# A change to a kernel

A Trainium2 kernel in raw Bass. Each change is traced through the code before it is run; then its result is given, and at the end why.

## The inputs

From the reference program:

~~~python
D_MODEL = 1024
BATCH = 1
SEQ = 512
DEPTH = 1
GDN_HEADS = 8
GDN_HEAD_DIM = 128
GDN_WIDTH = GDN_HEADS * GDN_HEAD_DIM
GDN_CHUNK = 64
CONV_K = 5
DIL_GROUPS = ((128, 1), (512, 4), (2048, 16))
DIL_N_GROUPS = 3
DIL_HEADS_PER_GROUP = 4
DIL_HEADS = DIL_N_GROUPS * DIL_HEADS_PER_GROUP
DIL_HEAD_DIM = 128
DIL_WIDTH = DIL_HEADS * DIL_HEAD_DIM
DIL_OUT_WIDTH = DIL_HEADS_PER_GROUP * DIL_HEAD_DIM
DIL_BLOCK = 64
REL_BUCKETS = 32
REL_MAX_DIST = 1024
D_FF = 4 * D_MODEL
EPS = 1e-6
NEG = -1e30
C_QA = 0
C_KA = C_QA + GDN_WIDTH
C_VA = C_KA + GDN_WIDTH
C_ZA = C_VA + GDN_WIDTH
C_AF = C_ZA + GDN_WIDTH
C_AB = C_AF + GDN_HEADS
C_BF = C_AB + GDN_HEADS
C_BB = C_BF + GDN_HEADS
C_QB = C_BB + GDN_HEADS
C_KB = C_QB + DIL_WIDTH
C_VB = C_KB + DIL_WIDTH
C_GA = C_VB + DIL_WIDTH
C_GB = C_GA + D_MODEL
IN_COLS = C_GB + D_MODEL
GRID_W = 64
HEAD_DIM = 64
RWKV_HEADS = 8
RWKV_WIDTH = RWKV_HEADS * HEAD_DIM
DECAY_RANK = 64
ICLR_RANK = 64
GATE_RANK = 128
NA_HEADS = 8
N_GROUPS = 4
def setup_inputs(seed=0):
    out = dict(first_inputs(seed))
    for name, value in second_inputs(seed + 1).items():
        if name != "x":
            out[name + "_2"] = value
    return out
def setup_inputs(seed=0):
    import zlib
    import numpy as np
    out = dict(_drawn_inputs(seed))
    spreads = {}
    factors = {'norm1_g_2': 5.305,
     'w_up_f_2': 3.574,
     'w_up_b_2': 3.596,
     'k_a_2': 2.777,
     'lnx_g_2': 64.0,
     'lnx_b_2': 64.0,
     'q_gain_2': 25.886,
     'k_gain_2': 27.119,
     'rpb_2': 31.662,
     'b_gate_2': 25.955,
     'norm2_g_2': 11.932,
     'b_router_group_2': 64.0,
     'b_router_expert_2': 28.2,
     'k_k_2': 7.341}
    for name, (base, spread) in spreads.items():
        noise = np.random.default_rng([zlib.crc32(name.encode()), seed]).standard_normal(out[name].shape)
        drawn = base * np.exp(spread * noise) if base else spread * noise
        out[name] = __import__('jax').numpy.asarray(drawn.astype(out[name].dtype))
    for name, factor in factors.items():
        out[name] = (out[name] * factor).astype(out[name].dtype)
    return out
~~~

## The kernel

This version passes the check below. Parts that the changes do not touch are left out, as marked.

~~~python
import math
from contextlib import ExitStack, contextmanager
from collections import namedtuple
import numpy as np
import concourse.bass as bass
from concourse import mybir
F32 = mybir.dt.float32
F32R = mybir.dt.float32r
ALU = mybir.AluOpType
ACT = mybir.ActivationFunctionType
AX = mybir.AxisListType.X
U32 = mybir.dt.uint32
ds = bass.ds
P = 128
T = 512
NT = T // P
D = 1024
KT = D // P
# ... lines 19 to 31 left out
RW = 512
R_LORA = 3 * RW
N_Q, N_K, N_V = 1920, 2432, 2944
N_GA, N_GB = 3456, 4480
# ... lines 36 to 98 left out
def bcast_rows(row, n, width, parts=P):
# ... lines 100 to 123 left out
        self.used.append(self.nc.alloc_semaphore(name=f"{self.name}_{name}"))
        return self.used[-1]
    def sems(self, name, n):
        return [self.sem(f"{name}{i}") for i in range(n)]
    def sb(self, name, shape, dt=F32):
        return self.ctx.enter_context(self.nc.sbuf_tensor(f"{self.name}_{name}", shape, dt))
    def banks(self, n=8):
        return [self.ctx.enter_context(self.nc.psum_tensor(f"{self.name}_bank{i}", [P, 512], F32)) for i in range(n)]
    def block(self):
        return self.ctx.enter_context(self.nc.Block())
# ... lines 134 to 140 left out
def norm_phase(nc, G, name, gain, first=None, gains=None, parts=None, early=()):
# ... lines 142 to 148 left out
        bank = ph.banks()
        block = ph.block()
        done = 1 if gains is not None else 0
# ... lines 152 to 241 left out
        def _(pe):
            if first is not None:
                pe.wait_ge(s.const_in, 16)
            for t in range(NT):
                pe.wait_ge(s.h_ready, t + 1)
                turn_rows(pe, bank[2 * t:2 * t + 2], h[:, t, :], G.c("ident"), s.turned)
# ... lines 248 to 258 left out
        w_in_sem = ph.sems("w_in", 2)
        hh = ph.sb("hh", [P, KT, T], F32R)
        hl = ph.sb("hl", [P, KT, T], F32R)
# ... lines 262 to 264 left out
        bias = ph.sb("bias", [P, DHG, LINES, P])
# ... lines 266 to 271 left out
        bank = ph.banks()
        block = ph.block()
        LW = LINE + 1
        obT = G.obT[:].rearrange("p h (l s) -> p h l s", s=SIG)
# ... lines 276 to 281 left out
        cols = [(C_QB, C_KB)[m % 2] + (m // 2) * DHG * P if m < 6 else C_VB + (m - 6) * DHG * P for m in range(W9)]
        order = (0, 1, 6, 2, 3, 4, 7, 5, 8)
# ... lines 284 to 519 left out
def products(pe, bank, left, right, pairs, start=True, stop=True):
    for n, (l, r) in enumerate(pairs):
        pe.matmul(bank, left(0, l), right(0, r), start=(start and n == 0), stop=False)
        pe.matmul(bank, left(0, l), right(1, r), start=False, stop=False)
        ins = pe.matmul(bank, left(1, l), right(0, r), start=False, stop=(stop and n == len(pairs) - 1))
    return ins
# ... lines 526 to 528 left out
    xr = G.X[:].rearrange("p a b -> p (a b)")
    return xr[:, 0:256].rearrange("p (k c) -> p k c", k=KT), [xr[:, a:a + D].rearrange("p (k c) -> p k c", k=KT) for a in (2 * D, 3 * D)]
def gdn_phase(nc, G, w_in, dt_row, alog_row, convw, norm_col, hh, hl, gc_dram, nt_dram, inv_dram, early, gate_cols, gates_dram, logits_back):
    with Phase(nc, "gdn", "small h_h h_l ab abs_ sc1 sc2 sc3 gd cum cums expd gt turned gts gc_out gcb hi lo proj conv sq vs zs "
# ... lines 533 to 560 left out
        gst = ph.sb("gst", [P, T])
# ... lines 562 to 567 left out
        bank = ph.banks()
        block = ph.block()
        xr, yr, hr = (a.rearrange("p a b -> p (a b)") for a in (G.X[:], G.Y[:], G.hT[:]))
# ... lines 571 to 578 left out
        units = 2 * KT - 2
        nblocks = 4 * GH + units
# ... lines 581 to 585 left out
        cols = (None, C_KA, C_QA, C_VA, C_ZA)
# ... lines 587 to 605 left out
        def emptied(r):
            g, b = place_of(r)
            if b == 0:
                return s.gs, unit_of(r) + 1
            return (s.zs, g + 1) if b == 4 else (s.conv, 3 * g + b)
# ... lines 611 to 633 left out
            def store(u):
                sp.wait_ge(s.gs, u + 1)
                sp.dma_start(gates_dram[u // 2, :, u % 2, :], gst[:]).then_inc(s.gate_out, 16)
# ... lines 637 to 708 left out
            def lower(r):
                if r < nblocks:
                    pool.wait_ge(s.hi, r + 1)
                    pool.tensor_tensor(ws[:, r % 2, 1], raw[r], ws[:, r % 2, 0], ALU.subtract).then_inc(s.lo, 1)
# ... lines 713 to 976 left out
            def higher(r):
                if r < nblocks:
                    act.wait_ge(w_ready[r % 2], 16 * (r // 2) + 16)
                    if r >= 2:
                        act.wait_ge(s.proj, r - 1)
                    act.activation(ws[:, r % 2, 0], raw[r], ACT.Copy).then_inc(s.hi, 1)
# ... lines 983 to 993 left out
            def gate(u):
                r = block_of(u)
                act.wait_ge(s.proj, r + 1)
                if u:
                    act.wait_ge(s.gate_out, 16 * u)
                act.activation(gst[:], bank[r % 2][:, :], ACT.Copy).then_inc(s.gs, 1)
# ... lines 1000 to 1100 left out
        def _(dve):
# ... lines 1102 to 1215 left out
            for p in periods:
# ... lines 1217 to 1257 left out
                if i is not None:
                    take_yz(i, 2)
# ... lines 1260 to 1269 stand in the diff
        wbs = ph.sb("wbs", [P, 2, 2, kb, P], F32R)
# ... lines 1271 to 1276 stand in the diff
        hh, hl = parts
        xr = G.X[:].rearrange("p a b -> p (a b)")
        wb = xr[:, wb_room * D:wb_room * D + 2 * kb * P].rearrange("p (j k c) -> p j k c", j=2, k=kb)
        branch = [G.oaT[:, k, :] for k in range(ka)] + [G.obT[:, k, :] for k in range(kb)]
        @block.sync
        def _(sp):
# ... lines 1283 to 1293 left out
            def load_logits(q):
                if q < 2:
                    sp.sem_inc(sg_ready[q], 16)
                else:
                    sp.wait_ge(s.mixed, q - 1)
                    sp.dma_start(sg[:, q % 2], gates_dram[q]).then_inc(sg_ready[q % 2], 16)
            load_logits(0)
            load_logits(1)
# ... lines 1302 to 1307 stand in the diff
                if q < last:
                    load_logits(q)
            sp.wait_ge(s.b_l, KT)
# ... lines 1311 to 1352 left out
        def _(act):
            def high_a(q):
                act.wait_ge(a_ready[q % 2], 16 * (q // 2) + 16)
                if q >= 2:
                    act.wait_ge(s.a_mm, q - 1)
                act.activation(was[:, q % 2, 0], wa[q % 2], ACT.Copy).then_inc(s.a_h, 1)
            def high_b(q):
                act.wait_ge(b_ready[q % 2], 16 * (q // 2) + 16)
                if q >= 2:
                    act.wait_ge(s.b_mm, q - 1)
                act.activation(wbs[:, q % 2, 0], wb[:, q % 2], ACT.Copy).then_inc(s.b_h, 1)
            def split(k):
                act.activation(oh[:, k, :], branch[k], ACT.Copy).then_inc(s.o_h, 1)
# ... lines 1366 to 1387 stand in the diff
            high_b(1)
            sigmoids(1)
# ... lines 1390 to 1394 left out
        def _(dve):
# ... lines 1396 to 1400 left out
            for q in range(KT):
                j = q % 2
                dve.wait_ge(s.sig, q + 1)
                for n, done in enumerate((s.a_mm, s.b_mm)):
                    if q == last:
# ... lines 1406 to 1597 stand in the diff
    with Phase(nc, name, "w_h w_l m_h m_l done bsq mean broot gain_in x_ready xsq xroot h_ready turned parted up_in up_h up_l "
               "rows_out route_in logits chain") as ph:
# ... lines 1600 to 1604 left out
        bank = ph.banks()
        block = ph.block()
# ... lines 1607 to 1740 left out
        def _(pool):
            for k in range(KT):
                pool.wait_ge(s.w_h, k + 1)
                pool.tensor_tensor(ws[:, k, 1], wr[:, out_room[k % 4], :], ws[:, k, 0], ALU.subtract).then_inc(s.w_l, 1)
            if first_up is not None:
                pool.wait_ge(s.up_h, 1)
                pool.tensor_tensor(ms[:, :, 1, 0:DE], first_up[0][:], ms[:, :, 0, 0:DE], ALU.subtract)
# ... lines 1748 to 1828 left out
        bank = ph.banks()
        block = ph.block()
# ... lines 1831 to 2021 left out
        bank = ph.banks(3)
        block = ph.block()
        @block.sync
        def _(sp):
            for q in range(2):
                load_experts(sp, weights, q, q)
# ... lines 2028 to 2042 left out
        def _(act):
            act.wait_ge(s.dif, 1)
            act.activation(w4[:, 1], w4[:, 1], ACT.Exp).then_inc(s.e1, 1)
            act.wait_ge(s.dif, 2)
            act.activation(c1[:, 6], c1[:, 6], ACT.Exp).then_inc(s.e2, 1)
# ... lines 2048 to 2145 left out
        wgu, wd, g_ready, u_ready, dn_ready = weights[3:]
        h_in, y_out = (ph.sems(n, 2) for n in ("h_in", "y_out"))
        bank = ph.banks()
        block = ph.block()
        hT, Y = G.hT[:].rearrange("p k t -> p (k t)"), G.Y[:].rearrange("p t d -> p (t d)")
# ... lines 2151 to 2155 left out
        order = [0, 1, 2] + [n for m in range(6) for n in (NEXP // 2 + m, 3 + 2 * m, 4 + 2 * m)]
# ... lines 2157 to 2191 left out
        def _(pool):
            for q in range(PAIRS):
                j = q % 2
                if q >= 2:
                    pool.wait_ge(s.turned, 2 * (q - 1))
                pool.indirect_dma_start(hg[:, j, :], None, rows_dram, bass.IndirectOffsetOnAxis(rows[:, pair_of[q]:pair_of[q] + 1], 0)
                                        ).then_inc(h_in[j], 16)
# ... lines 2199 to 2322 left out
        yg = ph.sb("yg", [P, 2 * NT, D])
        block = ph.block()
        @block.gpsimd
        def _(pool):
            for m in range(2 * NT):
                pool.indirect_dma_start(yg[:, m, :], None, y_dram, bass.IndirectOffsetOnAxis(place[:, m // 2, m % 2:m % 2 + 1], 0)
                                        ).then_inc(got[m], 16)
# ... lines 2330 to 2341 left out
        def _(sp):
            for t in range(NT):
                sp.wait_ge(s.sum, t + 1)
                sp.dma_start(out[0, t * P:(t + 1) * P, :], G.X[:, t, :]).then_inc(s.out, 16)
            sp.wait_ge(s.out, 16 * NT)
def grid_attention_phase(nc, G, w_in, rpb, gains, hh, hl, x_dram, early):
    PAIR, UNITS = 4, 8
    with Phase(nc, "na", "toep small hi lo proj copied sqd ssq lnd rn qk vtr vtok masked logits taken negmax expd "
# ... lines 2350 to 2354 left out
        bias = ph.sb("bias", [P, 8, 14, 64])
# ... lines 2356 to 2364 left out
        bank = ph.banks()
        block = ph.block()
# ... lines 2367 to 2369 left out
        cols = (N_Q, N_K, N_V)
# ... lines 2371 to 2400 left out
        def _(pool):
            for r in range(last):
                pool.wait_ge(s.hi, r + 1)
                pool.tensor_tensor(ws[:, r % 2, 1], wr[:, r % 2], ws[:, r % 2, 0], ALU.subtract).then_inc(s.lo, 1)
# ... lines 2405 to 2489 left out
            def higher(r):
                if r < last:
                    act.wait_ge(w_ready[r % 2], 16 * (r // 2) + 16)
                    if r >= 2:
                        act.wait_ge(s.proj, r - 1)
                    act.activation(ws[:, r % 2, 0], wr[:, r % 2], ACT.Copy).then_inc(s.hi, 1)
# ... lines 2496 to 2561 left out
        def _(dve):
# ... lines 2563 to 2614 left out
            for i in range(PAIR):
                for m in range(UNITS):
# ... lines 2617 to 2623 left out
                    if m == 3 and i + 1 < PAIR:
                        unit_q(i + 1)
# ... lines 2626 to 2636 stand in the diff
        mu = ph.sb("mu", [P, 4, 9])
# ... lines 2638 to 2654 left out
        vb = ph.sb("vb", [P, T])
# ... lines 2656 to 2661 left out
        blk = ph.sb("blk", [64, HB, HB])
# ... lines 2663 to 2669 stand in the diff
        GA = xr[:, 0:2048].rearrange("p (e d n c) -> p e d n c", e=2, d=2, n=NT)
        NN = xr[:, 2048:4096].rearrange("p (d e n c) -> p d e n c", d=2, e=2, n=NT)
# ... lines 2672 to 2680 left out
        AN, CT, BT, CN = range(4)
        A_, R_ = range(2)
        incl, strict = (G.c("le"), G.c("ge")), (G.c("lt"), G.c("gt"))
        wv = w_in.rearrange("(k p) c -> p k c", p=P)
        raw = [hr[:, q * D:q * D + D].rearrange("p (k c) -> p k c", k=KT) for q in range(2)]
        nt_rows = nt_dram.rearrange("(b r) (j i) -> b j r i", b=NBLK, j=HB)
# ... lines 2687 to 2695 stand in the diff
            return a.rearrange("p n c -> p (n c)")
        def wide(bank_):
            return bank_[:, :].rearrange("p (n c) -> p n c", n=NT)
        def hd(e):
            return slice(HR * e, HR * e + HR)
# ... lines 2701 to 2709 stand in the diff
            if q < LORA:
                return mul[:, q, t:t + 1]
            j = (q - LORA) % 3
            return mu[:, (q - LORA) // 3, 3 * j + t:3 * j + t + 1]
# ... lines 2714 to 2717 left out
        def _(sp):
            def load(q):
                if q < 2:
                    sp.sem_inc(s.w_in, 16)
                elif q < nblocks:
# ... lines 2723 to 2728 stand in the diff
            for dst, src in ((mul[:], A.mu_lora), (mu[:], A.mu_rkv), (par[:], A.rw_par), (a0[:], A.a0), (gup[:], A.g_up[0]),
# ... lines 2730 to 2744 stand in the diff
                        src = NN[c0].rearrange("p d e n c -> p (d e n) c")
                        sp.dma_start(nt_rows[(b % 2) * 4 + b // 2], src[:, :, c0]).then_inc(s.nt_out, 16)
# ... lines 2747 to 2759 left out
                    for b in range(NBLK):
# ... lines 2761 to 2774 stand in the diff
            def lower(q):
                if q < nblocks:
                    pool.wait_ge(s.hi, q + 1)
                    pool.tensor_tensor(ws[:, q % 2, 1], raw[q] if q < 2 else wr[:], ws[:, q % 2, 0], ALU.subtract).then_inc(s.lo, 1)
# ... lines 2779 to 2789 left out
            def solve(g):
# ... lines 2791 to 2803 left out
                pool.tensor_copy(XX[:, 1], X.rearrange("q i j -> q j i")).then_inc(s.sub, 1)
                c.clear()
            for q in range(6):
# ... lines 2807 to 2829 stand in the diff
                    pool.wait_ge(s.kd, g + 1)
# ... lines 2831 to 2842 left out
        def _(pe):
            todo = []
            def fill(n):
                for _ in range(n):
                    if not todo:
                        return
# ... lines 2849 to 2860 stand in the diff
                                   [(k, k)], start=(k == 0), stop=(k == KT - 1))
                    if k == KT - 1:
                        ins.then_inc(s.proj, 1)
# ... lines 2864 to 2926 left out
            def gram_n(g, m):
# ... lines 2928 to 2933 stand in the diff
                    pe.wait_ge(s.shift, LORA + 3 * g + 3)
# ... lines 2935 to 3037 left out
            for o in range(16):
                up(o)
# ... lines 3040 to 3050 stand in the diff
                    fill(5 if g is not None else 3)
# ... lines 3052 to 3134 left out
        def _(act):
            def higher(q):
                if q < nblocks:
                    act.wait_ge(s.w_in, 16 * q + 16)
                    if q >= 2:
# ... lines 3140 to 3150 stand in the diff
                if r % 2 == 0:
                    act.activation(ft[:, b, d, R_], bank[7][:, :], ACT.Exp)
                    act.activation(Kz[:, d], bank[7][:, :], ACT.Exp, scale=-1.0).then_inc(s.ex, 1)
# ... lines 3154 to 3160 left out
            def root(g):
# ... lines 3162 to 3164 left out
                act.activation(rn[:], rn[:], ACT.Exp, scale=-0.5).then_inc(s.rn, 1)
            def rates(g):
                act.wait_ge(s.af, 8)
# ... lines 3168 to 3175 stand in the diff
                if t == 0 and g == 0:
                    act.wait_ge(s.spill, 32)
                if t == 2:
                    act.activation(vz[:, 0:HR], bank[(g + t) % 2][:, 0:HR], ACT.Copy)
                dst = (tk[:, 0, 0], tk[:, 1, 0], vtok[:], tk[:, 0, 1], tk[:, 1, 1], RV[:, 0], RV[:, 1])[t]
                act.activation(dst, src, ACT.Copy).then_inc(s.tok, 1)
            higher(0)
# ... lines 3183 to 3210 left out
            higher(7)
# ... lines 3212 to 3226 stand in the diff
                    rates(g)
# ... lines 3228 to 3247 stand in the diff
                    act.activation(ysb[:], bank[6][:, :], ACT.Copy).then_inc(s.yc, 1)
                if g is not None:
                    take(g, 0)
# ... lines 3251 to 3262 stand in the diff
                if i is not None:
                    act.wait_ge(s.var, i + 1)
                    act.activation(rn[:], bank[7][:, :], ACT.Ln, bias=G.eps[:, 1:2], scale=1.0 / HR).then_inc(s.rvl, 1)
# ... lines 3266 to 3275 left out
        def _(dve):
# ... lines 3277 to 3283 stand in the diff
                for e in range(2):
# ... lines 3285 to 3300 left out
            def unit(g):
                dve.wait_ge(s.rn, g + 1)
                c.link(dve.scalar_tensor_tensor(kk[:], rkv[:, 1, :], par[:, g, 0:1], rn[:], ALU.mult, ALU.mult))
# ... lines 3304 to 3497 left out
def build(nc, A, out):
# ... lines 3499 to 3501 left out
    nt_dram = nc.dram_tensor("diagonal_blocks", (64, HB * HB), F32, kind="Internal").ap()
    gates_dram = nc.dram_tensor("gate_logits", (KT, P, 2, T), F32, kind="Internal").ap()
    inv_dram = nc.dram_tensor("inverse_blocks", (4 * 32, HB * HB), F32, kind="Internal").ap()
    x_dram = nc.dram_tensor("residual_rows", (T, D), F32, kind="Internal").ap()
    ob_dram = nc.dram_tensor("branch_rows", (P, NT * T), F32, kind="Internal").ap()
# ... lines 3507 to 3509 left out
    with ExitStack() as ctx:
        G = Shared()
        G.const = ctx.enter_context(nc.sbuf_tensor("const", [P, NCONST], F32))
        G.X = ctx.enter_context(nc.sbuf_tensor("X", [P, NT, D], F32))
        G.hT = ctx.enter_context(nc.sbuf_tensor("hT", [P, KT, T], F32))
        G.c = lambda n, a=0, b=None: G.const[:, CC[n][0] + a:CC[n][0] + (CC[n][1] if b is None else b)]
        G.eps = ctx.enter_context(nc.sbuf_tensor("eps", [P, 4], F32))
        G.Y = ctx.enter_context(nc.sbuf_tensor("Y", [P, NT, D], F32))
        G.row_sums = ctx.enter_context(nc.sbuf_tensor("row_sums", [P, 6, NT], F32))
        G.mT = G.Y[:].rearrange("p t (a c) -> p (t a) c", a=2)
        room = G.Y[:].rearrange("p t d -> p (t d)")[:, 0:2048].rearrange("p (b k c) -> p b k c", b=2, k=KT)
# ... lines 3521 to 3527 stand in the diff
                   early=[(room[:, n], wi[:, :, c0:c0 + P], 0) for n, c0 in enumerate((C_QB, C_KB))])
        with nc.sbuf_tensor("obT1", [P, NT, T], F32) as G.obT:
# ... lines 3530 to 3532 left out
            with nc.sbuf_tensor("oaT1", [P, KT, T], F32) as G.oaT, nc.sbuf_tensor("hh1", [P, KT, T], F32R) as hh, \
                    nc.sbuf_tensor("hl1", [P, KT, T], F32R) as hl:
# ... lines 3535 to 3542 left out
        with nc.sbuf_tensor("split1", [P, KT, 2, T], F32R) as ms, nc.sbuf_tensor("hh3", [P, KT, T], F32R) as hh, \
                nc.sbuf_tensor("hl3", [P, KT, T], F32R) as hl, nc.sbuf_tensor("wu", [P, KT, DE], F32) as wu:
# ... lines 3545 to 3547 left out
        w_in2 = A.w_in_2[0]
        wi2 = w_in2.rearrange("(k p) c -> p k c", p=P)
        with branches(nc, G, 2):
            with nc.sbuf_tensor("hh2", [P, KT, T], F32R) as hh, nc.sbuf_tensor("hl2", [P, KT, T], F32R) as hl:
                norm_phase(nc, G, "n3", None, None, gains, (hh, hl),
                           [(room[:, n], wi2[:, :, c0:c0 + P], 0) for n, c0 in enumerate((N_Q, N_K))])
# ... lines 3554 to 3562 stand in the diff
                      router=(A.w_router, A.b_router, logits))
# ... lines 3564 to 3571 left out
            ready = [ex.sems(n, 6) for n in ("g_ready", "u_ready", "dn_ready")]
# ... lines 3573 to 3595 left out
~~~

## The check

Each version is built for the chip and then run in the instruction-level simulator with its race detector on. The run must end, and the outputs must be finite and agree with the reference within bounds. A version can fail by a data race, a semaphore race, a deadlock, NaN or inf, wrong values, a read of memory that it has not written, or a refusal by the build. The simulator fills memory that was never written with NaN and refuses most reads of bytes that still belong to an earlier tile.

## Change 1, to the kernel above

~~~diff
--- before.py
+++ after.py
@@ -1260,10 +1260,10 @@
                     chain(i)
                 convolve(10)
                 c.clear()
-def merge_from_logits(nc, G, name, w_a, w_b, gate_view, w_out, parts, gates_dram, wg, wa, sg, wb_room, out_room):
+def merge_from_logits(nc, G, name, w_a, w_b, gate_view, w_out, parts, gates_dram, wg, wa, sg, wb_room, out_room, gate_bias=None):
     ka, kb = w_a.shape[0] // P, w_b.shape[0] // P
     last = KT - 1
-    with Phase(nc, name, "o_h o_l gate_h first_l second_l gate_in a_h a_l b_h b_l gate_mm a_mm b_mm sig part mixed next_in") as ph:
+    with Phase(nc, name, "o_h o_l gate_h first_l second_l gate_in bias_in a_h a_l b_h b_l gate_mm a_mm b_mm sig part mixed next_in") as ph:
         s = ph.s
         a_ready, b_ready, sg_ready = (ph.sems(n, 2) for n in ("a_ready", "b_ready", "sg_ready"))
         was = ph.sb("was", [P, 2, 2, ka, P], F32R)
@@ -1271,6 +1271,7 @@
         wgs = ph.sb("wgs", [P, 2, 2, KT, P], F32R)
         oh = ph.sb("oh", [P, ka + kb, T], F32R)
         ol = ph.sb("ol", [P, ka + kb, T], F32R)
+        gb = ph.sb("gb", [P, KT, 2])
         bank = ph.banks()
         block = ph.block()
         va, vb = (w.rearrange("(k p) c -> p k c", p=P) for w in (w_a, w_b))
@@ -1302,6 +1303,8 @@
             sp.dma_start(wg[1], gate_view).then_inc(s.gate_in, 16)
             load_branches(0)
             load_branches(1)
+            if gate_bias is not None:
+                sp.dma_start(gb[:], gate_bias).then_inc(s.bias_in, 16)
             sp.dma_start(G.X[:, out_room[0], :], w_out[0:P, :]).then_inc(s.next_in, 16)
             for q in range(2, KT):
                 load_branches(q)
@@ -1366,22 +1369,30 @@
             def sigmoids(q):
                 if q < last:
                     act.wait_ge(sg_ready[q % 2], 16 * (q // 2) + 16)
-                    act.activation(sg[:, q % 2], sg[:, q % 2], ACT.Sigmoid).then_inc(s.sig, 1)
+                    if gate_bias is None:
+                        act.activation(sg[:, q % 2], sg[:, q % 2], ACT.Sigmoid).then_inc(s.sig, 1)
+                        return
+                    if q == 0:
+                        act.wait_ge(s.bias_in, 16)
+                    for n in range(2):
+                        ins = act.activation(sg[:, q % 2, n, :], sg[:, q % 2, n, :], ACT.Sigmoid, bias=gb[:, q, n:n + 1])
+                    ins.then_inc(s.sig, 1)
                     return
                 act.wait_ge(s.mixed, q - 1)
                 for n in range(2):
                     act.wait_ge(s.gate_mm, n + 1)
-                    act.activation(sg[:, q % 2, n, :], bank[6 + n][:, :], ACT.Sigmoid).then_inc(s.sig, 1)
+                    act.activation(sg[:, q % 2, n, :], bank[6 + n][:, :], ACT.Sigmoid,
+                                   bias=gb[:, q, n:n + 1] if gate_bias is not None else 0.0).then_inc(s.sig, 1)
             act.activation(wgs[:, 0, 0], wg[0], ACT.Copy).then_inc(s.gate_h, 1)
             high_a(0)
             split(0)
             split(1)
             act.wait_ge(s.gate_in, 16)
             act.activation(wgs[:, 1, 0], wg[1], ACT.Copy).then_inc(s.gate_h, 1)
-            for k in range(2, 6):
+            for k in range(2, ka - 2):
                 split(k)
             high_b(0)
-            for k in range(6, ka + kb):
+            for k in range(max(2, ka - 2), ka + kb):
                 split(k)
             sigmoids(0)
             high_a(1)
@@ -1406,192 +1417,6 @@
                         dve.wait_ge(s.sig, q + n + 1)
                     dve.wait_ge(done, q + 1)
                     dve.tensor_tensor(sg[:, j, n, :], sg[:, j, n, :], bank[2 * j + n][:, :], ALU.mult).then_inc(s.part, 1)
-                dve.wait_ge(s.part, 2 * q + 2)
-                dve.tensor_tensor(G.mT[:, q, :], sg[:, j, 0, :], sg[:, j, 1, :], ALU.add).then_inc(s.mixed, 1)
-def merge_phase(nc, G, name, w_a, w_b, wg_dram, cols, w_out, gate_bias, parts, gate_room, ready, rooms):
-    ka, kb = w_a.shape[0] // P, w_b.shape[0] // P
-    with Phase(nc, name, "o_h o_l gate_h gate_l a_h a_l b_h b_l gate_mm a_mm b_mm sig part mixed bias_in next_in") as ph:
-        s = ph.s
-        a_ready, b_ready, g_ready = (ph.sems(n, 2) for n in ("a_ready", "b_ready", "g_ready"))
-        was = ph.sb("was", [P, 2, ka, P], F32R)
-        wbs = ph.sb("wbs", [P, 2, kb, P], F32R)
-        wgs = ph.sb("wgs", [P, 3, 2, KT, P], F32R)
-        oh = ph.sb("oh", [P, ka + kb, T], F32R)
-        ol = ph.sb("ol", [P, ka + kb, T], F32R)
-        gb = ph.sb("gb", [P, KT, 2])
-        bank = ph.banks()
-        block = ph.block()
-        va, vb, vg = (w.rearrange("(k p) c -> p k c", p=P) for w in (w_a, w_b, wg_dram))
-        hh, hl = parts
-        sg_room, wb_room, out_room = rooms
-        xr, hr = (t[:].rearrange("p a b -> p (a b)") for t in (G.X, G.hT))
-        wg = [hr[:, a * D:a * D + D].rearrange("p (k c) -> p k c", k=KT) for a in gate_room]
-        wa = [hr[:, a * D:a * D + ka * P].rearrange("p (k c) -> p k c", k=ka) for a in range(4) if a not in gate_room]
-        wb = xr[:, wb_room * D:wb_room * D + 2 * kb * P].rearrange("p (j k c) -> p j k c", j=2, k=kb)
-        sg = xr[:, sg_room * D:(sg_room + 2) * D].rearrange("p (j n t) -> p j n t", j=2, n=2)
-        branch = [G.oaT[:, k, :] for k in range(ka)] + [G.obT[:, k, :] for k in range(kb)]
-        def unit(q, n):
-            return 2 * (q - ready) + n
-        @block.sync
-        def _(sp):
-            def load_gates(q):
-                for n in range(2):
-                    u = unit(q, n)
-                    if u < 2 and ready == 0:
-                        sp.sem_inc(g_ready[n], 16)
-                        continue
-                    if u >= 2:
-                        sp.wait_ge(s.gate_l, u - 1)
-                    sp.dma_start(wg[n], vg[:, :, cols[n] + q * P:cols[n] + (q + 1) * P]).then_inc(g_ready[n], 16)
-            def load_branches(q):
-                c0 = slice(q * P, (q + 1) * P)
-                if q == 0 and ready:
-                    sp.sem_inc(a_ready[0], 16)
-                else:
-                    if q >= 2:
-                        sp.wait_ge(s.a_l, q - 1)
-                        sp.wait_ge(s.b_l, q - 1)
-                    sp.dma_start(wa[q % 2], va[:, :, c0]).then_inc(a_ready[q % 2], 16)
-                sp.dma_start(wb[:, q % 2], vb[:, :, c0]).then_inc(b_ready[q % 2], 16)
-            for q in range(ready, 2):
-                load_gates(q)
-                if q == 0:
-                    load_branches(0)
-            if ready:
-                load_branches(0)
-            if gate_bias is not None:
-                sp.dma_start(gb[:], gate_bias).then_inc(s.bias_in, 16)
-            for q in range(KT):
-                if q + 2 < KT:
-                    load_gates(q + 2)
-                if q + 1 < KT:
-                    load_branches(q + 1)
-            for k in range(2):
-                if k:
-                    sp.wait_ge(s.b_l, KT)
-                sp.dma_start(G.X[:, out_room[k], :], w_out[k * P:(k + 1) * P, :]).then_inc(s.next_in, 16)
-            sp.wait_ge(s.next_in, 32)
-        @block.gpsimd
-        def _(pool):
-            def low_gate(q, n):
-                u = unit(q, n)
-                pool.wait_ge(s.gate_h, u + 1)
-                pool.tensor_tensor(wgs[:, u % 3, 1], wg[n], wgs[:, u % 3, 0], ALU.subtract).then_inc(s.gate_l, 1)
-            def low_branches(q):
-                pool.wait_ge(s.a_h, q + 1)
-                pool.tensor_tensor(was[:, 1], wa[q % 2], was[:, 0], ALU.subtract).then_inc(s.a_l, 1)
-                pool.wait_ge(s.b_h, q + 1)
-                pool.tensor_tensor(wbs[:, 1], wb[:, q % 2], wbs[:, 0], ALU.subtract).then_inc(s.b_l, 1)
-            if ready == 0:
-                low_gate(0, 0)
-                low_gate(0, 1)
-                low_gate(1, 0)
-            low_branches(0)
-            if ready == 0:
-                low_gate(1, 1)
-            for q in range(KT):
-                if q + 2 < KT:
-                    low_gate(q + 2, 0)
-                    low_gate(q + 2, 1)
-                if q + 1 < KT:
-                    low_branches(q + 1)
-        @block.tensor
-        def _(pe):
-            def gates(q):
-                for n in range(2):
-                    u = unit(q, n)
-                    pe.wait_ge(s.gate_l, u + 1)
-                    if u >= 4:
-                        pe.wait_ge(s.sig, u - 3)
-                    products(pe, bank[4 * (q % 2) + 2 + n][:, :], lambda part, k: wgs[:, u % 3, part, k, :],
-                             lambda part, k: (hh, hl)[part][:, k, :], [(k, k) for k in range(KT)]).then_inc(s.gate_mm, 1)
-            for q in range(ready, 2):
-                gates(q)
-            for q in range(KT):
-                j = q % 2
-                if q >= 2:
-                    pe.wait_ge(s.mixed, q - 1)
-                pe.wait_ge(s.a_l, q + 1)
-                for k in range(ka):
-                    if q == 0:
-                        pe.wait_ge(s.o_l, k + 1)
-                    ins = products(pe, bank[4 * j][:, :], lambda part, k: was[:, part, k, :],
-                                   lambda part, k: ol[:, k, :] if part else oh[:, k, :], [(k, k)], start=(k == 0), stop=(k == ka - 1))
-                ins.then_inc(s.a_mm, 1)
-                pe.wait_ge(s.b_l, q + 1)
-                for k in range(kb):
-                    if q == 0:
-                        pe.wait_ge(s.o_l, ka + k + 1)
-                    ins = products(pe, bank[4 * j + 1][:, :], lambda part, k: wbs[:, part, k, :],
-                                   lambda part, k: ol[:, ka + k, :] if part else oh[:, ka + k, :], [(k, k)], start=(k == 0), stop=(k == kb - 1))
-                ins.then_inc(s.b_mm, 1)
-                if q + 2 < KT:
-                    gates(q + 2)
-        @block.scalar
-        def _(act):
-            def high_gate(q, n):
-                u = unit(q, n)
-                act.wait_ge(g_ready[n], 16 * (u // 2) + 16)
-                if u >= 3:
-                    act.wait_ge(s.gate_mm, u - 2)
-                    act.wait_ge(s.gate_l, u - 2)
-                act.activation(wgs[:, u % 3, 0], wg[n], ACT.Copy).then_inc(s.gate_h, 1)
-            def high_a(q):
-                act.wait_ge(a_ready[q % 2], 16 * (q // 2) + 16)
-                if q:
-                    act.wait_ge(s.a_mm, q)
-                act.activation(was[:, 0], wa[q % 2], ACT.Copy).then_inc(s.a_h, 1)
-            def high_b(q):
-                act.wait_ge(b_ready[q % 2], 16 * (q // 2) + 16)
-                if q:
-                    act.wait_ge(s.b_mm, q)
-                act.activation(wbs[:, 0], wb[:, q % 2], ACT.Copy).then_inc(s.b_h, 1)
-            def split(k):
-                act.activation(oh[:, k, :], branch[k], ACT.Copy).then_inc(s.o_h, 1)
-            def sigmoids(q):
-                if q >= 2:
-                    act.wait_ge(s.mixed, q - 1)
-                for n in range(2):
-                    act.wait_ge(s.gate_mm, unit(q, n) + 1)
-                    act.activation(sg[:, q % 2, n, :], bank[4 * (q % 2) + 2 + n][:, :], ACT.Sigmoid,
-                                   bias=gb[:, q, n:n + 1] if gate_bias is not None else 0.0).then_inc(s.sig, 1)
-            if ready == 0:
-                high_gate(0, 0)
-                high_gate(0, 1)
-                high_gate(1, 0)
-            high_a(0)
-            for k in range(4):
-                split(k)
-            high_b(0)
-            for k in range(4, ka + kb):
-                split(k)
-            if gate_bias is not None:
-                act.wait_ge(s.bias_in, 16)
-            if ready == 0:
-                high_gate(1, 1)
-                sigmoids(0)
-                sigmoids(1)
-            for q in range(KT):
-                if q + 2 < KT:
-                    high_gate(q + 2, 0)
-                    high_gate(q + 2, 1)
-                if q + 1 < KT:
-                    high_a(q + 1)
-                    high_b(q + 1)
-                if q + 2 < KT:
-                    sigmoids(q + 2)
-        @block.vector
-        def _(dve):
-            for k in range(ka + kb):
-                dve.wait_ge(s.o_h, k + 1)
-                dve.tensor_tensor(ol[:, k, :], branch[k], oh[:, k, :], ALU.subtract).then_inc(s.o_l, 1)
-            for q in range(KT):
-                j = q % 2
-                for n, done in enumerate((s.a_mm, s.b_mm)):
-                    if q >= ready:
-                        dve.wait_ge(s.sig, unit(q, n) + 1)
-                    dve.wait_ge(done, q + 1)
-                    dve.tensor_tensor(sg[:, j, n, :], sg[:, j, n, :], bank[4 * j + n][:, :], ALU.mult).then_inc(s.part, 1)
                 dve.wait_ge(s.part, 2 * q + 2)
                 dve.tensor_tensor(G.mT[:, q, :], sg[:, j, 0, :], sg[:, j, 1, :], ALU.add).then_inc(s.mixed, 1)
 def out_phase(nc, G, name, w_out, rows, gain, ms, out_room, branch_gain=None, parts=None, first_up=None, rows_dram=None, router=None):
@@ -2626,11 +2451,11 @@
                     if m == 4 and i + 1 < PAIR:
                         unit_k(i + 1)
             take_out(PAIR - 1)
-def rwkv_phase(nc, G, w_in, A, hh, hl, ob_dram, nt_dram, inv_dram, early, gate_cols, gate_bias):
+def rwkv_phase(nc, G, w_in, A, hh, hl, ob_dram, nt_dram, inv_dram, early, gate_cols, gates_dram, logits_back):
     HR, PAIR, LORA = 64, 4, 3
     with Phase(nc, "rw", "w_in small set_ spill hi lo proj mid shift th up lwa sg af cum ex sq ssq rnl rn ar bz gr_n ntm nt_out nt_in "
                "nadd kd bona kz rf sub zero inv_out inv_in init x xs yz an ct w0 bt uu un su st rhs rr yy yc gr gm job tok krv "
-               "mean cen sqy var rvl rv yn yg gg fin bon bo vb ob_in gs gate_in chain pchain achain") as ph:
+               "mean cen sqy var rvl rv yn yg gg fin bon bo vb ob_in gs gate_out gate_in chain pchain achain") as ph:
         s = ph.s
         wr = ph.sb("wr", [P, KT, P])
         ws = ph.sb("ws", [P, 2, 2, KT, P], F32R)
@@ -2663,7 +2488,7 @@
         M = ph.sb("M", [P, HB, HB])
         XX = ph.sb("XX", [P, 2, HB, HB])
         outer = ph.sb("outer", [P, HB * HB])
-        gb = ph.sb("gb", [P, KT, 2])
+        gst = ph.sb("gst", [P, T])
         bank = ph.banks()
         block = ph.block()
         xr, hr = (a.rearrange("p a b -> p (a b)") for a in (G.X[:], G.hT[:]))
@@ -2687,9 +2512,21 @@
         nt_back = nt_dram.rearrange("(b d f) (j i) -> d b f j i", b=NBLK, d=2, j=HB)
         inv_out = inv_dram.rearrange("(a h m f) x -> a m h f x", a=2, h=NBLK // 2, m=4)
         inv_rows = inv_dram.rearrange("(b r) (i j) -> b i r j", b=NBLK, i=HB)
-        first_gate = LORA + 3 * PAIR
-        nblocks = first_gate + 4
-        gates = xr[:, 2048:4096].rearrange("p (u t) -> p u t", u=4)
+        order = [(o, None) for o in range(2 * LORA)]
+        begun = [len(order)]
+        for g, us in enumerate((2, 2, 2, 2, 6)):
+            u0 = 2 * g
+            order += [(None, u) for u in range(u0, u0 + us)]
+            if 0 < g < PAIR:
+                order += [(LORA + 3 * g + j, None) for j in range(3)]
+            begun.append(len(order))
+        nblocks = len(order)
+        number = {o: q for q, (o, u) in enumerate(order) if u is None}
+        gate_at = {u: q for q, (o, u) in enumerate(order) if u is not None}
+        units = len(gate_at)
+        def emptied(q):
+            o, u = order[q]
+            return (s.shift, o + 1) if u is None else (s.gs, u + 1)
         def chunk(d, st):
             return st if d == 0 else NT - 1 - st
         def flat(a):
@@ -2701,9 +2538,10 @@
         def B(d):
             return flat(TT[:, (CN, CT)[d], 0])
         def column(q):
-            if q >= first_gate:
-                return gate_cols[q - first_gate]
-            return R_LORA + q * P if q < LORA else (q - LORA) % 3 * RW + (q - LORA) // 3 * P
+            o, u = order[q]
+            if u is not None:
+                return gate_cols[u % 2] + u // 2 * P
+            return R_LORA + o * P if o < LORA else (o - LORA) % 3 * RW + (o - LORA) // 3 * P
         def goal(q):
             return (lo0, lo1, lo4[:])[q] if q < LORA else rkv[:, (q - LORA) % 3, :]
         def tap(q, t):
@@ -2723,6 +2561,9 @@
                     if q > 2:
                         sp.wait_ge(s.lo, q)
                     sp.dma_start(wr[:], wv[:, :, column(q):column(q) + P]).then_inc(s.w_in, 16)
+            def store(u):
+                sp.wait_ge(s.gs, u + 1)
+                sp.dma_start(gates_dram[u // 2, :, u % 2, :], gst[:]).then_inc(s.gate_out, 16)
             load(0)
             load(1)
             load(2)
@@ -2730,15 +2571,30 @@
                              (wup[0:HR, 0], A.w_up_f[0]), (wup[HR:P, 1], A.w_up_b[0]), (aup[0:HR, 0], A.a_up_f[0]),
                              (aup[HR:P, 1], A.a_up_b[0]), (w0[:, 0], bcast_rows(A.w0_f, 1, RW)), (w0[:, 1], bcast_rows(A.w0_b, 1, RW))):
                 sp.dma_start(dst, src).then_inc(s.small, 16)
-            sp.dma_start(gb[:], gate_bias).then_inc(s.spill, 16)
             sp.dma_start(ob_dram, G.obT[:].rearrange("p t c -> p (t c)")).then_inc(s.spill, 16)
             for q in range(3, 6):
                 load(q)
             for p in periods:
                 i, g = stages(p)
-                if g is not None:
-                    for q in range(3 * g + 6, 3 * g + 9):
-                        load(q)
+                b0 = begun[p + 1]
+                if p == -1:
+                    load(b0)
+                    load(b0 + 1)
+                    load(b0 + 2)
+                    store(0)
+                    load(b0 + 3)
+                    store(1)
+                    load(b0 + 4)
+                else:
+                    store(2 * p + 2)
+                    load(b0 + 3)
+                    store(2 * p + 3)
+                    load(b0 + 4)
+                    load(b0 + 5)
+                if i is not None and g is not None:
+                    load(b0 + 6)
+                    load(b0 + 7)
+                if g is not None:
                     sp.wait_ge(s.ntm, 4 * g + 4)
                     for b in range(NBLK):
                         c0 = slice(b * HB, (b + 1) * HB)
@@ -2761,14 +2617,20 @@
                         c0 = slice(b * HB, (b + 1) * HB)
                         dst = TT[c0].rearrange("p m e n c -> p (m e n) c")
                         sp.dma_start(dst[:, :, c0], inv_rows[(b % 2) * 4 + b // 2]).then_inc(s.inv_in, 16)
-            load(nblocks - 1)
             sp.wait_ge(s.yy, PAIR - 1)
             for dst, view in early:
                 sp.dma_start(dst, view).then_inc(s.gate_in, 16)
+            sp.wait_ge(s.yz, 6 * PAIR)
+            sp.wait_ge(s.gate_out, 16 * 4)
+            for dst, q in logits_back:
+                sp.dma_start(dst, gates_dram[q]).then_inc(s.gate_in, 16)
+            for u in range(units - 4, units):
+                store(u)
             sp.wait_ge(s.uu, 8 * (PAIR - 1) + 7)
             sp.dma_start(G.obT[:].rearrange("p t c -> p (t c)"), ob_dram).then_inc(s.ob_in, 16)
             sp.wait_ge(s.ob_in, 16)
-            sp.wait_ge(s.gate_in, 16 * len(early))
+            sp.wait_ge(s.gate_in, 16 * (len(early) + len(logits_back)))
+            sp.wait_ge(s.gate_out, 16 * units)
         @block.gpsimd
         def _(pool):
             c = Chain(pool, s.pchain)
@@ -2807,23 +2669,22 @@
                 lower(q)
             for p in periods:
                 i, g = stages(p)
-                if i is not None:
+                b0 = begun[p + 1]
+                if i is None:
+                    for q in range(b0, b0 + 4):
+                        lower(q)
+                else:
+                    lower(b0 + 2)
+                    lower(b0 + 3)
                     whole(i)
                     mask_b(i, 0)
-                if g is not None and i is not None:
-                    lower(3 * g + 5)
-                if i is not None:
+                    if g is not None:
+                        lower(b0 + 4)
                     mask_b(i, 1)
-                if g is not None:
-                    lower(3 * g + 6)
-                else:
-                    lower(nblocks - 2)
-                if i is not None:
+                    lower(b0 + 5 if g is not None else b0 + 4)
                     mask_b(i, 2)
-                if g is None:
-                    lower(nblocks - 1)
-                if g is not None:
-                    lower(3 * g + 7)
+                    lower(b0 + 6 if g is not None else b0 + 5)
+                if g is not None:
                     pool.wait_ge(s.nt_out, 128 * (g + 1))
                     for e in range(2):
                         pool.tensor_tensor(NTc[:, e], NTc[:, e], Xs[:, e], ALU.add).then_inc(s.nadd, 1)
@@ -2849,12 +2710,10 @@
                     q, k = todo.pop(0)
                     if k == 0:
                         pe.wait_ge(s.lo, q + 1)
-                        if q >= first_gate + 2:
-                            pe.wait_ge(s.gs, q - first_gate - 1)
-                        elif q >= 2:
-                            pe.wait_ge(s.shift, q - 1)
-                        g = (q - LORA) // 3
-                        if g > 0 and (q - LORA) % 3 == 0 and q <= first_gate:
+                        if q >= 2:
+                            pe.wait_ge(*emptied(q - 2))
+                        if q in begun[1:]:
+                            g = begun.index(q)
                             pe.wait_ge(s.tok, 7 * g)
                             pe.wait_ge(s.vb, g)
                     ins = products(pe, bank[q % 2][:, :], lambda part, k: ws[:, q % 2, part, k, :], lambda part, k: (hh, hl)[part][:, k, :],
@@ -2928,6 +2787,8 @@
                 e, d = m // 2, m % 2
                 if m == 0:
                     pe.wait_ge(s.shift, LORA + 3 * g + 2)
+                    if g == 0:
+                        pe.wait_ge(s.gs, 2)
                 elif m == 1:
                     pe.wait_ge(s.ex, 4 * g + 4)
                 elif m == 2:
@@ -3040,11 +2901,9 @@
                 fill(1 + o % 2)
             for p in periods:
                 i, g = stages(p)
-                if i is not None and g is not None:
-                    todo = [(q, k) for q in range(3 * g + 3, 3 * g + 6) for k in range(KT)]
-                elif g is None:
-                    todo = [(q, k) for q in range(first_gate, nblocks) for k in range(KT)]
-                if i is not None:
+                todo = [(q, k) for q in range(begun[p + 1], begun[p + 2]) for k in range(KT)]
+                if i is not None:
+                    fill(16)
                     x_mm(i, 0)
                     fill(3)
                     yz_mm(i, 0)
@@ -3140,11 +2999,11 @@
                         act.wait_ge(s.proj, q - 1)
                     act.activation(ws[:, q % 2, 0], raw[q] if q < 2 else wr[:], ACT.Copy).then_inc(s.hi, 1)
             def middle(q):
-                act.wait_ge(s.proj, q + 1)
+                act.wait_ge(s.proj, number[q] + 1)
                 g = (q - LORA) // 3
                 if g > 0:
                     act.wait_ge(s.vb, g)
-                act.activation(goal(q), bank[q % 2][:, :], ACT.Copy, scale=tap(q, 1)).then_inc(s.mid, 1)
+                act.activation(goal(q), bank[number[q] % 2][:, :], ACT.Copy, scale=tap(q, 1)).then_inc(s.mid, 1)
             def decays(g, r):
                 d, b = r // 2, g % 2
                 act.wait_ge(s.cum, 4 * g + r + 1)
@@ -3168,8 +3027,11 @@
                 for d in range(2):
                     act.activation(kd[:, d, :], af[:, d, g, :], ACT.Identity, bias=par[:, g, 5:6], scale=par[:, g, 1:2]).then_inc(s.ar, 1)
             def gate(u):
-                act.wait_ge(s.proj, first_gate + u + 1)
-                act.activation(gates[:, u], bank[(first_gate + u) % 2][:, :], ACT.Sigmoid, bias=gb[:, u // 2, u % 2:u % 2 + 1]).then_inc(s.gs, 1)
+                q = gate_at[u]
+                act.wait_ge(s.proj, q + 1)
+                if u:
+                    act.wait_ge(s.gate_out, 16 * u)
+                act.activation(gst[:], bank[q % 2][:, :], ACT.Copy).then_inc(s.gs, 1)
             def take(g, t):
                 act.wait_ge(s.job, 7 * g + t + 1)
                 src = four(bank[(g + t) % 2])
@@ -3212,15 +3074,24 @@
             act.preload_act_table_set("natural_log_exp_and_others")
             for p in periods:
                 i, g = stages(p)
+                b0 = begun[p + 1]
+                if i is not None:
+                    gate(2 * p + 2)
+                    higher(b0 + 2)
+                    gate(2 * p + 3)
+                    higher(b0 + 3)
                 if g is not None:
                     q = LORA + 3 * g
                     if i is not None:
                         middle(q)
-                        higher(q + 2)
+                        higher(b0 + 4)
                     decays(g, 0)
                     if i is not None:
                         middle(q + 1)
-                        higher(q + 3)
+                        higher(b0 + 5)
+                    else:
+                        gate(0)
+                        higher(b0 + 2)
                     square(g)
                     decays(g, 1)
                     root(g)
@@ -3228,20 +3099,22 @@
                     decays(g, 2)
                     if i is not None:
                         middle(q + 2)
-                        higher(q + 4)
+                        higher(b0 + 6)
+                    else:
+                        gate(1)
+                        higher(b0 + 3)
                     decays(g, 3)
                 if g is None:
-                    higher(nblocks - 2)
-                    act.wait_ge(s.yz, 6 * PAIR)
-                    gate(0)
+                    gate(units - 4)
+                    higher(b0 + 4)
                 if i is not None:
                     for st in range(NT):
                         for d in range(2):
                             act.wait_ge(s.uu, 8 * i + 2 * st + d + 1)
                             act.activation(un[:, d, st % 2, :], bank[3 + 2 * d][:, 0:P], ACT.Copy, scale=-1.0).then_inc(s.un, 1)
                         if g is None and st == 0:
-                            higher(nblocks - 1)
-                            gate(1)
+                            gate(units - 3)
+                            higher(b0 + 5)
                     act.wait_ge(s.yy, i + 1)
                     if i:
                         act.wait_ge(s.fin, i)
@@ -3251,12 +3124,12 @@
                     take(g, 1)
                     take(g, 2)
                 if g is None:
-                    gate(2)
+                    gate(units - 2)
                 if i is not None:
                     act.wait_ge(s.cen, i + 1)
                     act.activation(sq[:], ysb[:], ACT.Square).then_inc(s.sqy, 1)
                 if g is None:
-                    gate(3)
+                    gate(units - 1)
                 if g is not None:
                     take(g, 3)
                     take(g, 4)
@@ -3277,7 +3150,7 @@
             c = Chain(dve, s.chain)
             def neighbours(q):
                 dve.wait_ge(s.mid, q + 1)
-                dst, src = goal(q), bank[q % 2]
+                dst, src = goal(q), bank[number[q] % 2]
                 c.link(dve.scalar_tensor_tensor(dst[:, 1:T], src[:, 0:T - 1], tap(q, 0), dst[:, 1:T], ALU.mult, ALU.add))
                 dve.scalar_tensor_tensor(dst[:, 0:T - 1], src[:, 1:T], tap(q, 2), dst[:, 0:T - 1], ALU.mult, ALU.add).then_inc(s.shift, 1)
             def take_x(i, l):
@@ -3521,7 +3394,7 @@
         wi = A.w_in[0].rearrange("(k p) c -> p k c", p=P)
         def block(view, c0):
             return view[:, :, c0:c0 + P]
-        logits = G.X[:].rearrange("p a b -> p (a b)")[:, 0:2 * D].rearrange("p (j n t) -> p j n t", j=2, n=2)
+        logits, gate_room = (G.X[:].rearrange("p a b -> p (a b)")[:, a:a + 2 * D].rearrange("p (j n t) -> p j n t", j=2, n=2) for a in (0, 2 * D))
         def at(a):
             return G.hT[:].rearrange("p k t -> p (k t)")[:, a * D:a * D + D].rearrange("p (k c) -> p k c", k=KT)
         norm_phase(nc, G, "n1", A.ln_mix_pre, (A.x, A.const),
@@ -3554,9 +3427,10 @@
                 grid_attention_phase(nc, G, w_in2, A.rpb, A.gains, hh, hl, x_dram,
                                      [(at(q), block(wi2, R_LORA + q * P)) for q in range(2)])
                 rwkv_phase(nc, G, w_in2, A, hh, hl, ob_dram, nt2_dram, inv2_dram,
-                           [(at(0)[:, 0:4], A.w_o_rwkv[0].rearrange("(k p) c -> p k c", p=P)[:, :, 0:P])],
-                           (N_GA, N_GB, N_GA + P, N_GB + P), A.gate_bias)
-                merge_phase(nc, G, "m2", A.w_o_rwkv[0], A.w_o_na[0], w_in2, (N_GA, N_GB), A.w_out_2[0], A.gate_bias, (hh, hl), (2, 3), 2, (2, 1, (0, 1, 2, 3)))
+                           [(at(0)[:, 0:4], A.w_o_rwkv[0].rearrange("(k p) c -> p k c", p=P)[:, :, 0:P]), (at(1), block(wi2, N_GA + (KT - 1) * P))],
+                           (N_GA, N_GB), gates_dram, [(gate_room[:, q], q) for q in range(2)])
+                merge_from_logits(nc, G, "m2", A.w_o_rwkv[0], A.w_o_na[0], block(wi2, N_GB + (KT - 1) * P), A.w_out_2[0], (hh, hl), gates_dram,
+                                  [at(1), at(2)], [at(0)[:, 0:4], at(0)[:, 4:8]], gate_room, 1, (0, 1), A.gate_bias)
         logits = ctx.enter_context(nc.sbuf_tensor("logits", [P, NT, NGRP + NEXP], F32))
         with nc.sbuf_tensor("split2", [P, KT, 2, T], F32R) as ms:
             out_phase(nc, G, "o2", A.w_out_2[0], x_dram, A.norm2_g, ms, (0, 1, 2, 3), rows_dram=rows_dram,
~~~

### Trace

1. Hunks in order.
- `merge_from_logits`: gains `gate_bias`, semaphore `bias_in`, buffer `gb` [P, KT, 2], a bias DMA, biased sigmoids, and split ranges computed from `ka`.
- `merge_phase` is removed.
- `rwkv_phase` signature: takes `gates_dram` and `logits_back`, gains semaphore `gate_out`; `gb` becomes `gst` [P, T].
- Tables: `order`, `begun`, `number`, `gate_at` and `emptied` replace `first_gate`.
- `column` is rewritten and `store(u)` is added.
- Sync: the `gb` DMA on `s.spill` goes; loads and stores are rescheduled; the tail changes.
- Pool, tensor and scalar schedules are renumbered; `gram_n` gains a `gs` wait; `middle`, `neighbours` and `gate` use the new numbers.
- `build`: adds `gate_room`, and m2 now calls `merge_from_logits`.

2. The tables by hand. `order` starts with o0..o5, so begun[0]=6. Then u0,u1 (6,7), begun 8. Then u2,u3,o6,o7,o8 (8..12), begun 13. Then u4,u5,o9..o11, begun 18. Then u6,u7,o12..o14, begun 23. Then u8..u13, begun 29. So `nblocks`=29 and `units`=14, seven column pairs, and the eighth pair is left for the merge. `column` gives u=13 as N_GB + 6P. The merge receives N_GA+7P and N_GB+7P, so coverage is complete.

3. Does renumbering move a projection to another bank? o6 goes from block 6 to 10, o9 from 9 to 15, o12 from 12 to 20, and the first late gate from 15 to 23. Parity is kept in each case. `middle` and `neighbours` both use `bank[number[q] % 2]`, so both read the bank that was written.

4. Trips of the weight pipeline, taking the periods as -1..3.
- Scalar `higher`: p=-1 gives 8, 9; p=0 gives 10..14; p=1 gives 15..19; p=2 gives 20..24; p=3 gives 25..28.
- Pool `lower`: 6..9, 10..14, 15..19, 20..24, 25..28.
- Sync `load`: 6..10, 11..15, 16..20, 21..25, 26..28.

None is skipped or repeated. `load(13)` needs lo 13, from `lower(12)` after `mask_b(0, 0)`. Before the change, the load feeding the same scalar position, `load(9)`, needed `lower(8)` after that same mask. The dependence keeps its shape.

5. PSUM emptying. Block 8 waits for `emptied(6)` = gs 1, block 10 for gs 3, block 12 for shift 7, and block 13 for shift 8 plus tok 14 and vb 2. Gates 0 and 1 occupy banks 0 and 1 ahead of group 0's gram products, and `pe.wait_ge(s.gs, 2)` guards those. Whether the tensor queue reaches a `fill` in period -1 before that wait depends on lines left out.

6. Can stores of `gst` overlap? `gate(u)` waits `gate_out` 16u before writing, and `store(u)` waits gs u+1, so store u+1 cannot be issued before store u has landed. Each count therefore has one meaning. The Trainium skill's DMA page says two DMAs in flight on one semaphore blur an intermediate count; here only one is ever in flight. In the tail, `gate(11)` needs gate_out 176, hence store(10), which stands after yz 24 and the early loads. The old code also waited yz 24 before its first late gate. The final wait is 16*14=224, with 14 stores.

7. `logits_back` writes xr[2048:4096], which is NN's room, after yz 24. That is where and when the old `gates` were written. The preload into `at(1)` is guarded by yy 3; other uses of that hT room stand partly in omitted lines.

8. Merge. With ka=4, `range(2, 2)` is empty, then high_b(0), then splits 2..7, so all eight are made. With ka=8 the old 2..5 and 6..11 return. The bias wait at q=0 precedes every biased activation on that queue. `gb` is written by the DMA before any read. Rooms: wb at xr[D:2D], sg at 2D:4D, first output row block at 0:D; these are disjoint. A [P,1] bias pointer from SBUF is legal on ScalarE.

9. Space. rwkv replaces 64 bytes by 2048 per partition, and the m1 merge grows by 64 bytes. The totals cannot be formed from the printed lines.

10. The removed increment. The old sync code had two DMAs on `spill`:
- `sp.dma_start(gb[:], gate_bias).then_inc(s.spill, 16)`
- `sp.dma_start(ob_dram, G.obT[:]...).then_inc(s.spill, 16)`

The first is deleted, so `spill` now receives 16 in the printed code. Who waits on it? `take(g, t)` has `if t == 0 and g == 0: act.wait_ge(s.spill, 32)`. Is that line edited? The scalar hunk starting at old line 3168 covers eight old lines and ends at `src = four(bank[(g + t) % 2])`. The condition and the wait follow immediately and lie in no hunk. The next hunk begins at old line 3212. The wait for 32 stays.

11. Could another increment supply the missing 16? The old count of 32 equals exactly the two printed DMAs. The new stores go to `gate_out`, the early loads and logits to `gate_in`, and the bias load now lives in the merge on `bias_in`. `Phase` allocates its own semaphores, so m2's load cannot help, and m2 runs later anyway. No added line names `spill`. An omitted third increment that could land before either of those two would have left the old wait open to different increments.

12. Following it: at `take(0, 0)` the scalar queue waits for 32 while `spill` stays at 16. `s.tok` never advances. The tensor queue's block 8 waits for tok 7 and stops. `gate(2)` is never issued, so gs stays at 2 at most and sync stops at `store(2)` or at an earlier wait. Nothing else can free the scalar queue, on any schedule.

13. Weighing. The numbering, banks, logits path and merge rooms agree in the printed lines. The open points are the tensor fills in period -1, the other uses of the `at(1)` hT room and the space total. The stale `spill` threshold is certain on every schedule and stops the first `take` of the rwkv phase, before any changed merge code runs. The forecast is a hang at that wait.

Verdict before the run: it deadlocks (chance of passing: 3 in 100).

### Result

The version deadlocked.

~~~text
DeadlockException: Deadlock detected!
simulate(): machine quiescent with 25 timeline(s) still parked — deadlock:
  core 0 I-11509: parked on SemWait { wait: SyncWait { sync_type: semaphore, id: 170, ant_name: Some("rw_gs"), wait_mode: sem_ge_imm, wait_value: Some(3), wait_reg: None }, receive_overhead_ns: 0 }
  core 0 I-11775: parked on SemWait { wait: SyncWait { sync_type: semaphore, id: 104, ant_name: Some("rw_hi"), wait_mode: sem_ge_imm, wait_value: Some(11), wait_reg: None }, receive_overhead_ns: 35 }
  core 0 I-12451: parked on SemWait { wait: SyncWait { sync_type: semaphore, id: 154, ant_name: Some("rw_tok"), wait_mode: sem_ge_imm, wait_value: Some(1), wait_reg: None }, receive_overhead_ns: 12 }
[cut]
~~~

## Trying a fix

Steps 10 to 12 found it: `take(0, 0)` waits for `spill` 32 while one DMA now gives 16. The cut message fits: `rw_tok` never reaches 1, `rw_gs` misses the 3 of `store(2)`, and `rw_hi` misses the 11 of `lower(10)`. The repair must count one spill DMA.

~~~diff
--- before.py
+++ after.py
@@ -3037,5 +3037,5 @@
                 src = four(bank[(g + t) % 2])
                 if t == 0 and g == 0:
-                    act.wait_ge(s.spill, 32)
+                    act.wait_ge(s.spill, 16)
                 if t == 2:
                     act.activation(vz[:, 0:HR], bank[(g + t) % 2][:, 0:HR], ACT.Copy)
~~~

The remaining DMA is the copy of `G.obT` to `ob_dram`, and 16 is its full count, so `take(0, 0)` still starts only after the copy has landed. Later periods now run for the first time. Their loads, gates and stores agree by count, and 16 + 24 or 16 + 32 fills match the blocks. Likely risks are another user of `at(1)` when the new early load lands, and another `spill` wait, both in left-out lines. Chance of passing: 77 in 100.

The patched version passed the check.

The run bears out 16 as the threshold, and the check found no second fault behind the hang; it was not run on a chip. The patch cures the fault: the wait still covers the whole `ob_dram` copy. It adds no order and gives up nothing, and the printed lines show no other wait on `spill`. The forecast's "16 + 24 or 16 + 32 fills" rests partly on a guess at left-out `fill` calls.

## Why change 1 failed

The rule is arithmetic in the code: a threshold above the sum of all increments is never met. Before the change the bias DMA and the `ob_dram` DMA both counted on `spill`, and 32 meant that both had landed. The bias load was part of that sum, so it could not go without the threshold. The Trainium skill's DMA page has a completed DMA add 16, so a chip would hang too (not run).

The trace in hindsight. The forecast was right, and by the real cause. Steps 10 and 11 decided it: two `spill` DMAs became one, while the wait for 32 lay in no hunk.

One clause does not hold. Step 13 says that the hang comes "before any changed merge code runs". `merge_from_logits` existed before the change, while m2 still called `merge_phase`, so it served the first block's merge (the m1 merge of step 9). That merge runs before the rwkv phase, and with the edited function. The forecast does not rest on this clause.

Step 12 says "block 8 waits for tok 7 and stops". The printed message shows a wait for `tok` 1 and names no engine, so that the tensor queue got as far as block 8 is not shown. Its "`store(2)` or at an earlier wait" is settled at `store(2)` by the wait for `gs` 3.

Steps 5, 7 and 9 left doubts that rested on omitted lines: the fills of period -1, the `hT` room and the space total. The patched version keeps all of these and passes, which settles them for the simulator and the build.

To carry over. When a change removes or moves an instruction or a DMA that increments a semaphore, add up the increments that remain and compare the sum with every wait on that semaphore, also in lines outside the diff's hunks.
